# A change to a kernel

A Trainium2 kernel in raw Bass. Each change is traced through the code before it is run; then its result is given, and at the end why.

## The inputs

From the reference program:

~~~python
D_MODEL = 1024
BATCH = 1
SEQ = 512
DEPTH = 2
DEC_BATCH = 8
DEC_SEQ = 1
PAST_LEN = 256
PAGE_SIZE = 128
N_A = DEPTH // 2
N_B = DEPTH - N_A
HEAD_DIM = 64
N_HEADS = D_MODEL // (2 * HEAD_DIM)
QK_DIM = N_HEADS * 2 * HEAD_DIM
V_DIM = N_HEADS * 2 * HEAD_DIM
D_FF = ((8 * D_MODEL // 3 + 255) // 256) * 256
CONV_WIDTH = 31
ROPE_THETA = 10000.0
Q_BLOCK = 128
EPS = 1e-6
LAMBDA_STD = 0.1
kernel_name = "yoco_conformer_diffattn_step"
_drawn_inputs = setup_inputs
def setup_inputs(seed: int = 0) -> dict:
    key = jax.random.key(seed)
    ks = jax.random.split(key, 32)
    n_pages = PAST_LEN // PAGE_SIZE
    n_pool = (DEC_BATCH * n_pages * 5) // 4
    f32 = jnp.float32
    nrm = lambda k, shape, s: jax.random.normal(k, shape, f32) * s
    gain = lambda k, shape: 1.0 + 0.02 * jax.random.normal(k, shape, f32)
    page_table = jax.random.permutation(ks[5], n_pool)[:DEC_BATCH * n_pages]
    page_table = page_table.reshape(DEC_BATCH, n_pages).astype(jnp.int32)
    return {
        "x_prompt": nrm(ks[0], (BATCH, SEQ, D_MODEL), 1.0),
        "x_sample": nrm(ks[1], (DEC_BATCH, DEC_SEQ, D_MODEL), 1.0),
        "state_conv": nrm(ks[2], (N_A, DEC_BATCH, CONV_WIDTH - 1, D_MODEL), 0.5),
        "cache_k": nrm(ks[3], (n_pool, PAGE_SIZE, N_HEADS, 2 * HEAD_DIM), 1.0),
        "cache_v": nrm(ks[4], (n_pool, PAGE_SIZE, N_HEADS, 2 * HEAD_DIM), 1.0),
        "page_table": page_table,
        "norm_ffn": gain(ks[6], (DEPTH, 2, D_MODEL)),
        "ffn_w_in": nrm(ks[7], (DEPTH, 2, D_MODEL, 2 * D_FF), D_MODEL ** -0.5),
        "ffn_w_out": nrm(ks[8], (DEPTH, 2, D_FF, D_MODEL), D_FF ** -0.5),
        "norm_mix": gain(ks[9], (DEPTH, D_MODEL)),
        "conv_w_in": nrm(ks[10], (N_A, D_MODEL, 2 * D_MODEL), D_MODEL ** -0.5),
        "conv_b_in": nrm(ks[11], (N_A, 2 * D_MODEL), 0.02),
        "conv_dw": nrm(ks[12], (N_A, CONV_WIDTH, D_MODEL), CONV_WIDTH ** -0.5),
        "conv_dw_b": nrm(ks[13], (N_A, D_MODEL), 0.02),
        "conv_ln_g": gain(ks[14], (N_A, D_MODEL)),
        "conv_ln_b": nrm(ks[15], (N_A, D_MODEL), 0.02),
        "conv_w_out": nrm(ks[16], (N_A, D_MODEL, D_MODEL), D_MODEL ** -0.5),
        "conv_b_out": nrm(ks[17], (N_A, D_MODEL), 0.02),
        "kv_norm": gain(ks[18], (D_MODEL,)),
        "w_kv": nrm(ks[19], (D_MODEL, QK_DIM + V_DIM), D_MODEL ** -0.5),
        "w_q": nrm(ks[20], (N_B, D_MODEL, QK_DIM), D_MODEL ** -0.5),
        "lambda_q1": nrm(ks[21], (N_B, HEAD_DIM), LAMBDA_STD),
        "lambda_k1": nrm(ks[22], (N_B, HEAD_DIM), LAMBDA_STD),
        "lambda_q2": nrm(ks[23], (N_B, HEAD_DIM), LAMBDA_STD),
        "lambda_k2": nrm(ks[24], (N_B, HEAD_DIM), LAMBDA_STD),
        "subln_g": gain(ks[25], (N_B, 2 * HEAD_DIM)),
        "w_o": nrm(ks[26], (N_B, V_DIM, D_MODEL), V_DIM ** -0.5),
        "norm_final": gain(ks[27], (D_MODEL,)),
    }
def setup_inputs(seed=0):
    import zlib
    import numpy as np
    out = dict(_drawn_inputs(seed))
    spreads = {}
    factors = {'norm_ffn': 3.76,
     'norm_mix': 2.667,
     'conv_b_in': 2.754,
     'conv_ln_g': 3.259,
     'conv_ln_b': 2.867,
     'kv_norm': 2.906,
     'lambda_q1': 4.077,
     'lambda_k1': 6.874,
     'subln_g': 41.346,
     'norm_final': 9.702,
     'conv_b_out': 5.392}
    for name, (base, spread) in spreads.items():
        noise = np.random.default_rng([zlib.crc32(name.encode()), seed]).standard_normal(out[name].shape)
        drawn = base * np.exp(spread * noise) if base else spread * noise
        out[name] = __import__('jax').numpy.asarray(drawn.astype(out[name].dtype))
    for name, factor in factors.items():
        out[name] = (out[name] * factor).astype(out[name].dtype)
    return out
~~~

## The kernel

This version passes the check below. Parts that the changes do not touch are left out, as marked.

~~~python
import math
from contextlib import ExitStack
import numpy as np
import concourse.bass as bass
from concourse import mybir
from concourse.alu_op_type import AluOpType as ALU
F32 = mybir.dt.float32
F32R = mybir.dt.float32r
BF16 = mybir.dt.bfloat16
I32 = mybir.dt.int32
ACT = mybir.ActivationFunctionType
AX = mybir.AxisListType
P = 128
D = 1024
KD = D // P
SEQ = 512
NS = 8
T = SEQ + NS
HALF = T // 2
FF = 2816
KF = FF // P
HEADS = 8
HD = 64
CW = 31
# ... lines 25 to 30 left out
LAM_INIT = 0.8 - 0.6 * math.exp(-0.3 * 1)
# ... lines 32 to 35 left out
PAIRS = KD // 2
# ... lines 37 to 39 left out
NEG = -1.0e30
# ... lines 41 to 48 left out
C_ID, C_ROT, C_MASK, C_PAIR, C_EVEN, C_ODD = 0, P, 2 * P, 3 * P, 3 * P + HD, 3 * P + HD + 1
NCST = C_ODD + 1
# ... lines 51 to 60 left out
        self.kind, self.tiles, self.chunks, self.weights, self.f, self.part = kind, tiles, chunks, weights, f, part
# ... lines 62 to 82 left out
        for part, n in enumerate(PARTS):
# ... lines 84 to 91 left out
    for ph in phases:
        ph.chunk0, ph.unit0, ph.pair0, ph.h0, ph.group0 = item, unit, pairs, h, group
# ... lines 94 to 103 left out
        if ph.kind in ("conv_in", "k", "q") or ph.kind == "up" and ph.part == 0:
            ph.set = sets
            sets += 1
        elif ph.kind in ("v", "up"):
# ... lines 108 to 111 left out
def trunk(nc, xT, vec_d, cst_d, rope_d, lam_d, stateT, state, cache_k, cache_v, pages, w_in, w_out, c_in, c_out,
# ... lines 113 to 116 left out
    for ph in phases:
        KIND.setdefault(ph.kind, []).append(ph)
    last_phase = phases[-1]
    with ExitStack() as ctx:
# ... lines 121 to 149 left out
        cst = place("cst", [P, NCST])
        ones_d = place("ones_d", [P, P])
        ident_b = place("ident_b", [P, P], BF16)
        mask_b = place("mask_b", [P, P], BF16)
# ... lines 154 to 156 left out
        sub_g = place("sub_g", [P, 1])
        lam_s = place("lam_s", [1, 8])
# ... lines 159 to 174 left out
        XG, HH, HL = where["xg_hi"][0], where["h_hi"][0], where["h_lo"][0]
# ... lines 176 to 183 left out
        lam_row, lam_prod = over(XG + 122720, 2080, [("lam_row", [1, 4, HD]), ("lam_prod", [1, 2, HD])])
# ... lines 185 to 230 left out
        ps_all = ctx.enter_context(nc.psum_tensor("ps_all", [P, 8, 512], F32))
# ... lines 232 to 234 left out
        ps_stat_up = ps_all[:, 6:8, 0:HALF]
# ... lines 236 to 258 left out
        inputs = sem("inputs")
        in_rope = [sem("in_rope_k"), sem("in_rope_q")]
        const_done = sem("const_done")
        mask_made = sem("mask_made")
        lam_step = sem("lam_step")
# ... lines 264 to 271 left out
        out_done = sem("out_done")
# ... lines 273 to 320 left out
        N_IN = 16 * 3
# ... lines 322 to 331 left out
        def opens(ph, g):
            return ph is phases[0] and g == 0
# ... lines 334 to 351 left out
        for ph in phases:
# ... lines 353 to 374 left out
        def raw_of(ph, s, width=KD * P):
# ... lines 376 to 394 left out
        def col(name, i):
            at = VEC[name] + i
            return vec[:, at:at + 1]
# ... lines 398 to 449 left out
        def store_pairs(engine, half, pairs):
            cols = slice(half * HALF, (half + 1) * HALF)
            for i in pairs:
                engine.wait_ge(final_done[half], 2 * i + 2)
                engine.dma_start(y_d[:, 2 * i:2 * i + 2, cols], x[:, 2 * i:2 * i + 2, cols]).then_inc(out_done, 16)
        @block.sync
        def _(sp):
            def load(ph, n):
# ... lines 458 to 495 left out
            sp.dma_start(cst[:, :], cst_d).then_inc(inputs, 16)
            sp.dma_start(lam_row[0:1, :, :], lam_d).then_inc(inputs, 16)
            sp.dma_start(pages_s[0:1, :], pages).then_inc(inputs, 16)
            for m in range(4):
                load_past(m)
            for ph in phases:
# ... lines 502 to 520 left out
                else:
                    if ph.kind == "up" and ph.part == 0 and ph.f == 1:
                        sp.wait_ge(h_ready, ph.h0)
                    if ph.kind == "up" and ph.part == 0 and ph.f == 3:
                        sp.wait_ge(chunk_used, ph.prev.chunk0 + 1)
                    for c in range(OPENING if ph is first else 0, n):
                        if ph.kind == "up" and ph.part == 0 and ph.f == 2 and c == 7:
                            sp.wait_ge(chunk_used, ph.chunk0)
                        load(ph, c)
                    if ph.kind == "up" and ph.part == 1 and ph.f == 0:
# ... lines 531 to 536 left out
            sp.wait_ge(out_done, N_OUT)
        @block.tensor
        def _(pe):
# ... lines 540 to 574 left out
            def opening(ph, i, pairs):
# ... lines 576 to 579 left out
                for j in pairs:
                    if i < 2:
                        pe.wait_ge(first_lo, 3 * j + 2 + i)
                    for q in range(2):
                        for half in range(2):
# ... lines 585 to 591 left out
                            for k, (w, m) in enumerate(((w_hi, hi), (w_hi, lo), (w_lo, hi))):
                                mm = nc.tensor.matmul(ps_all[:, bank, 0:HALF], w[:, ring, j * GW + q * P:j * GW + (q + 1) * P], m,
                                                      start=i % 2 == 0 and j == 0 and k == 0,
                                                      stop=i % 2 == 1 and j == PAIRS - 1 and k == 2)
                if pairs[-1] == PAIRS - 1:
                    mm.then_inc(chunk_used, 1)
            def product(ph, g, i, q, pairs=range(PAIRS)):
                n, room = first_item(ph, g) + i, rooms[ph.f]
                bank, ring = bank_of(ph, g, i) + q, n % RING
                if pairs[0] == 0 and q == 0:
# ... lines 602 to 604 left out
                    elif opens(ph, g - 1) and i < 4:
# ... lines 606 to 617 left out
                for j in pairs:
                    if opens(ph, g - 1) and i == 2:
                        pe.wait_ge(xg_ready, READY_BEFORE[ph.set] + j + 1)
                    elif g == 0 and ph.part == 0:
                        pe.wait_ge(xg_ready, READY_BEFORE[ph.set] + j + 1 + (SEGMENT_OF[i] if j == PAIRS - 1 else 0))
                    hi, lo = room.x_hi[:, j, STEPS_OF[i], :], room.x_lo[:, j, STEPS_OF[i], :]
                    for k, (w, m) in enumerate(((w_hi, hi), (w_hi, lo), (w_lo, hi))):
                        mm = nc.tensor.matmul(ps_all[:, bank, 0:HALF], w[:, ring, j * GW + q * P:j * GW + (q + 1) * P], m,
                                              start=j == 0 and k == 0, stop=j == PAIRS - 1 and k == 2)
                if pairs[-1] == PAIRS - 1 and q:
# ... lines 628 to 676 left out
            def turn_v(m):
# ... lines 678 to 682 left out
                for t in range(SEQ // P):
                    mm = nc.tensor.transpose(ps_all[:, 6, t * P:(t + 1) * P], t_gate[:, m % 2, t * P:(t + 1) * P],
                                             cst[:, C_ID:C_ID + P])
                mm.then_inc(v_turned, 1)
            def scores(s):
# ... lines 688 to 699 left out
                for c in range(2):
                    mm = nc.tensor.matmul(ps_all[:, 2 * (s % 2) + c, keys - P:keys], ident_b[:, :], mask_b[:, :],
                                          start=False, stop=True)
                mm.then_inc(scores_done, 1)
            def turn_a(s):
# ... lines 705 to 715 left out
                for k in range(s % (SEQ // P) + 1):
                    mm = nc.tensor.transpose(ps_all[:, 4, k * P:(k + 1) * P],
                                             at_n[:, s % 2, k * P:(k + 1) * P], cst[:, C_ID:C_ID + P])
# ... lines 719 to 728 left out
            def turn_o(h):
# ... lines 730 to 732 left out
                for t in range(SEQ // P):
                    mm = nc.tensor.transpose(ps_all[:, 7, t * P:(t + 1) * P], o_raw[h % 2][:, t, :], cst[:, C_ID:C_ID + P])
                mm.then_inc(o_turned, 1)
            def turn_q():
                pe.wait_ge(rope_done, 2 * KD - 1)
                pe.wait_ge(last_roped, 1)
                for h in range(HEADS):
                    mm = nc.tensor.transpose(ps_all[0:NS, 5 + 2 * (h // 4), h % 4 * P:(h % 4 + 1) * P],
                                             qT[:, h, SEQ:T] if h < HEADS - 1 else q_last[:, 2, :], cst[:, C_ID:C_ID + P])
                mm.then_inc(q_turned, 1)
            def sample_scores(n):
# ... lines 744 to 747 left out
                for g in range(NPG):
                    nc.tensor.matmul(ps_all[rows, SAMPLE_BANK[n], g * P:(g + 1) * P], s_dec[:, g, mine].rearrange("p b j -> p (b j)"),
                                     cst[:, C_ID:C_ID + P], start=True, stop=True)
                nc.tensor.matmul(ps_all[rows, SAMPLE_BANK[n], PAST:PAST + 1], z_dec[:, mine].rearrange("p b h c -> p (b h c)"),
                                 ones_d[:, 0:1], start=True, stop=True).then_inc(d_scores, 1)
            def turn_samples(n):
                rows, half = slice(n * HD, (n + 1) * HD), HD // 2
                pe.wait_ge(d_weights, n + 1)
                for g in range(NPG):
                    nc.tensor.matmul(ps_all[:, SAMPLE_BANK[n], g * HD:g * HD + half], p_dec[rows, g * P:(g + 1) * P],
                                     cst[rows, C_PAIR + n * half:C_PAIR + (n + 1) * half], start=True, stop=True)
                nc.tensor.matmul(ps_all[:, SAMPLE_BANK[n], 2 * HD:2 * HD + half], p_dec[rows, PAST:PAST + 1].broadcast_to([HD, P]),
                                 cst[rows, C_PAIR + n * half:C_PAIR + (n + 1) * half], start=True, stop=True).then_inc(d_turned, 1)
# ... lines 761 to 769 left out
            def attention():
                pe.wait_ge(in_kt, 16)
                pe.wait_ge(mask_made, 2)
                scores(0)
                pe.wait_ge(drained, Q0 + KD)
                nc.tensor.matmul(ps_all[:, 5, 0:NS], cst[:, C_ROT:C_ROT + P], t_gate[:, (KD - 1) % 2, SEQ:T], start=True, stop=True
# ... lines 776 to 804 left out
                for h in range(HEADS):
                    at_f, c = h % 4 * P, h // 4
                    rows = slice(c * HD, (c + 1) * HD)
                    mm = nc.tensor.matmul(ps_all[:, 4 + c, h % 4 * NS:(h % 4 + 1) * NS], av[rows, at_f:at_f + P],
                                          cst[rows, C_ID + c * HD + h:C_ID + (c + 1) * HD:HEADS], start=True, stop=True)
# ... lines 810 to 817 left out
                nc.tensor.matmul(ps_all[:, 4, 0:HD], inv[0:HD, 0:1].broadcast_to([HD, P]), cst[0:HD, C_ID:C_ID + HD],
# ... lines 819 to 823 left out
            for ph in phases:
# ... lines 825 to 833 left out
                def up():
                    for g in range(ph.groups):
                        if opens(ph, g):
                            for pairs in (range(2), range(2, PAIRS)):
                                for i in range(2):
                                    opening(ph, i, pairs)
                            opening(ph, 2, range(PAIRS))
                            opening(ph, 3, range(PAIRS))
                            continue
                        if g == 0 and ph.part == 0:
                            early, late = range(PAIRS - 1), range(PAIRS - 1, PAIRS)
# ... lines 845 to 852 left out
                        else:
                            for i in range(2):
                                for q in range(2):
                                    product(ph, g, i, q)
                                if i == 0 and opens(ph, g - 1):
                                    variance(sums, (first_copied, 2), ps_stat_up)
                        for i in range(2, ITEMS):
                            if i == 5 and g == 0 and fresh(ph):
                                variance(sums, (taken, sums_of(ph, g, 3)), ps_stat_up)
                            elif i == 3 and g == 0 and ph.part == 0 and ph.f == 2:
# ... lines 863 to 899 left out
                if ph is phases[1]:
                    pe.wait_ge(lam_step, 4)
                    nc.tensor.matmul(ps_all[:, 7, 300:301], ones_d[0:1, :], lam_s[0:1, 4:5], start=True, stop=True
                                     ).then_inc(lam_step, 1)
# ... lines 904 to 910 left out
        def _(act):
            def round_hi(n):
# ... lines 913 to 932 left out
                nc.scalar.activation(w_hi[:, n % RING, 0:width], src, ACT.Copy).then_inc(hi_made, 1)
            def step(n):
                if n + 2 < len(items):
                    round_hi(n + 2)
            def ahead(ph, g, c):
                step(ph.chunk0 + 4 * g + c)
            def copy_x(s, m):
                stage, apart = stage_of(s, m // 2), 2 if s == 0 else 1
                if m % 2 == 0 and m >= 2 * apart:
                    act.wait_ge(xg_ready, READY_BEFORE[s] + m // 2 - apart + 1)
                to = stage[:, B11:B11 + 2, :] if m % 2 == 0 else stage[:, B21:B21 + 2, :]
                nc.scalar.activation(to, halves(x[:, m, :]), ACT.Copy, scale=gain(s, m)).then_inc(x_copied, 1)
            def combos_hi(s, j, first, end, sums, copies):
# ... lines 946 to 948 left out
                nc.scalar.activation(rooms[ffn_of(s)].x_hi[:, j, first:end, :], stage_of(s, j)[:, first:end, :], ACT.Copy
                                     ).then_inc(xg_hi_made, 1)
            def pair_hi(s, m):
                copy_x(s, m)
                pair_combos(s, m)
            def pair_combos(s, m):
                j = m // 2
                if s == 0:
                    if m % 2:
                        combos_hi(s, j, 0, PAIRS, 4, 2)
                elif j < PAIRS - 1:
                    if m % 2:
                        combos_hi(s, j, 0, 7, 4, 2)
                elif m % 2 == 0:
                    combos_hi(s, j, *SEGMENTS[0], 0, 1)
                else:
                    combos_hi(s, j, *SEGMENTS[1], 0, 2)
                    combos_hi(s, j, *SEGMENTS[2], 2, 2)
                    combos_hi(s, j, *SEGMENTS[3], 3, 2)
                    combos_hi(s, j, *SEGMENTS[4], 4, 2)
# ... lines 969 to 971 left out
            def root(stat, load=True):
                roots[0] += 1
                if load:
                    load_log_exp()
                act.wait_ge(var_done, roots[0])
                nc.scalar.activation(halves(rstd[:, :]), stat, ACT.Ln, bias=eps_c[:, 0:1]).then_inc(rooted, 1)
                act.wait_ge(rooted, 2 * roots[0] - 1)
                nc.scalar.activation(rstd[:, :], rstd[:, :], ACT.Exp, scale=-0.5).then_inc(rooted, 1)
            def first_square(m):
                if m >= 3:
                    act.wait_ge(summed, m - 1)
                nc.scalar.activation(sq[:, m % 2, :] if m else acc[:, :], x[:, m, :], ACT.Square).then_inc(squared, 1)
# ... lines 984 to 986 left out
            def first_pair(j):
                act.wait_ge(x_in[j], 16)
                room = rooms[0]
                for half, to in enumerate((room.x_hi[:, j, B11, :], b12_hi[:, j, :])):
                    nc.scalar.activation(to, x[:, 2 * j, half * HALF:(half + 1) * HALF], ACT.Copy, scale=gain(0, 2 * j)
                                         ).then_inc(first_hi, 1)
                nc.scalar.activation(room.x_hi[:, j, B21:B21 + 2, :], halves(x[:, 2 * j + 1, :]), ACT.Copy, scale=gain(0, 2 * j + 1)
                                     ).then_inc(first_hi, 1)
            first_pair(0)
            round_hi(0)
            first_pair(1)
# ... lines 998 to 1019 stand in the diff
                    act.wait_ge(gate_made, 2 * (ph.group0 + g))
                    if g == 0 and ph.part:
                        act.wait_ge(x_made, KD * (len(PARTS) * ph.f + ph.part))
                    elif g == 0 and ph.f == 2:
                        act.wait_ge(v_turned, KD)
                        act.wait_ge(vs_copied, KD)
                    b = bank_of(ph, g, 0)
                    nc.scalar.activation(t_gate[:, :, HALF:T], ps_all[:, b:b + 2, 0:HALF], ACT.Copy).then_inc(p1_copied, 1)
                def silu(g, cols=slice(0, T), made=2):
                    act.wait_ge(gate_made, 2 * (ph.group0 + g) + (1 if cols.start == 0 and made == 1 else 2))
                    nc.scalar.activation(t_act[:, :, cols], t_act[:, :, cols], ACT.Silu).then_inc(act_done, made)
                def hidden_hi(g, cols=slice(0, T), made=2):
                    act.wait_ge(h_made, 2 * (ph.group0 + g) + (1 if cols.start == 0 and made == 1 else 2))
                    if ph.f == 2 and ph.part == 0 and g == 0:
                        act.wait_ge(kv_out, N_KV_OUT)
                    nc.scalar.activation(rooms[ph.f].h_hi[:, 2 * g:2 * g + 2, cols], t_out[:, :, cols], ACT.Copy
                                         ).then_inc(h_hi_made, made)
                first, second, last = slice(0, HALF), slice(HALF, T), ph.groups - 1
                def copy_first(i):
                    to, scale = ((t_gate, 1.0), (rooms[0].up, -1.0))[i]
                    act.wait_ge(chunk_used, 2 * i + 2)
                    nc.scalar.activation(to[:, :, :].rearrange("p q (h c) -> p (q h) c", h=2), ps_all[:, 4 * i:4 * i + 4, 0:HALF],
                                         ACT.Copy, scale=scale).then_inc(first_copied, 1)
# ... lines 1043 to 1062 stand in the diff
                        elif not g and i == 5 and fresh(ph):
                            root(ps_stat_up)
                        elif g == last and i == 4:
# ... lines 1066 to 1072 stand in the diff
            def last_root():
                for half in range(2):
                    cols = slice(half * HALF, (half + 1) * HALF)
                    act.wait_ge(half_added, half + 1)
                    nc.scalar.activation(sq[:, 1, cols], x[:, KD - 1, cols], ACT.Square).then_inc(half_squared, 1)
                    act.wait_ge(half_var, half + 1)
                    nc.scalar.activation(rstd[:, cols], ps_stat[:, half, :], ACT.Ln, bias=eps_c[:, 0:1]).then_inc(half_rooted, 1)
                    act.wait_ge(half_rooted, 2 * half + 1)
                    nc.scalar.activation(rstd[:, cols], rstd[:, cols], ACT.Exp, scale=-0.5).then_inc(half_rooted, 1)
            def residual(ph):
                if not ph.final:
                    for c in range(ph.chunks):
                        step(ph.chunk0 + c)
# ... lines 1086 to 1090 left out
                for m in range(KD):
# ... lines 1092 to 1096 left out
                    if m == 0:
                        step(ph.chunk0)
                    if ph.kind == "down":
                        act.wait_ge(x_made, KD * (len(PARTS) * ph.f + ph.part) + m + 1)
# ... lines 1101 to 1105 left out
                    def following():
                        if m < KD - 1:
                            step(ph.chunk0 + m + 1)
                    if s in (2, 6):
                        if m == 0 and s == 2:
                            act.wait_ge(out_done, 16 * 2)
# ... lines 1112 to 1115 left out
                        else:
                            copy_x(s, m)
                            following()
                            pair_combos(s, m)
                            square()
                    else:
                        if s is not None:
                            nc.scalar.activation(at(xg_hi, m), at(x, m), ACT.Copy, scale=gain(s, m)).then_inc(xg_hi_made, 1)
                        square()
                        following()
            def conv_in(ph):
                def sigmoid(g, q):
                    act.wait_ge(drained, ph.unit0 + 4 * g + 2 * q + 1)
                    nc.scalar.activation(t_act[:, q, :], t_gate[:, q, :], ACT.Sigmoid, bias=col("b_in", KD + 2 * g + q)
                                         ).then_inc(act_done, 1)
                def diagonals(m, slot, first, count):
                    v, _, _ = shares(m)
                    for i in range(first, first + count):
                        nc.scalar.activation(diagonal(slot, i), cst[:, C_ID:C_ID + P], ACT.Copy,
                                             scale=col("dw", KD * (v + i) + m)).then_inc(diag_made, 1)
                def body(g):
                    for q in range(2):
# ... lines 1138 to 1140 left out
                        nc.scalar.activation(at(tail, m), glu[:, q, SEQ:CW - 1 + T], ACT.Copy)
# ... lines 1142 to 1144 left out
                        for i in range(count):
                            j = v + n + i
                            nc.scalar.activation(products[q][i], glu[:, q, j:j + SEQ], ACT.Copy, scale=col("dw", KD * j + m)
# ... lines 1148 to 1168 left out
                act.dma_start(conv_d, tail[:, :, :]).then_inc(out_done, 16)
                root(ps_stat)
                for m in range(KD):
                    act.wait_ge(ln_scaled, m + 1)
                    nc.scalar.activation(t_act[:, m % 2, :], t_gate[:, m % 2, :], ACT.Silu, scale=col("ln_g", m),
                                         bias=col("ln_b", m)).then_inc(ln_done, 1)
                    act.wait_ge(ln_done, m + 1)
                    nc.scalar.activation(h_hi[:, MIX + m, :], t_act[:, m % 2, :], ACT.Copy).then_inc(h_hi_made, 1)
# ... lines 1177 to 1195 left out
            def store_v(m):
                act.wait_ge(v_turned, m + 1)
                nc.scalar.activation(v_tok[:, m, :], ps_all[:, 6, :], ACT.Copy).then_inc(v_copied, 1)
# ... lines 1199 to 1201 left out
            def v(ph):
                for c in range(KD):
                    step(ph.chunk0 + c)
                    if c == 0:
# ... lines 1206 to 1208 left out
                        copy_x(4, 0)
                        continue
                    copy_x(4, c)
                    if c == 1:
                        act.wait_ge(k_out, N_K_OUT)
                    if c < KD - 1:
                        pair_combos(4, c)
                        store_v(c - 1)
                    else:
                        store_v(c - 1)
                        pair_combos(4, c)
                for i in range(2):
                    step(ph.next.chunk0 + i)
            def attention():
                def exps(s):
# ... lines 1224 to 1229 left out
                    for c in range(2):
                        e = nc.scalar.activation(pr[:, s % 2, c, 0:keys], ps_all[:, 2 * (s % 2) + c, 0:keys], ACT.Exp,
# ... lines 1232 to 1234 left out
                def copy_q():
                    act.wait_ge(q_turned, 1)
                    for i in range(2):
                        nc.scalar.activation(q_row[:, i * SEQ:(i + 1) * SEQ], ps_all[0:NS, 5 + 2 * i, :], ACT.Copy
# ... lines 1239 to 1241 left out
                def head_hi(h):
                    act.wait_ge(o_turned, h + 1)
                    nc.scalar.activation(h_hi[:, MIX + h, 0:SEQ], ps_all[:, 7, :], ACT.Copy, scale=sub_g[:, 0:1]
                                         ).then_inc(o_hi_made, 1)
                def set_diagonals(s):
# ... lines 1247 to 1251 left out
                    for c, ident in ((0, cst[:, C_ID:C_ID + P]), (1, ident_l[:, :])):
                        nc.scalar.activation(at_n[:, s % 2, c * P:(c + 1) * P], ident, ACT.Copy,
# ... lines 1254 to 1257 left out
                for s in range(STEPS + 1):
# ... lines 1259 to 1263 left out
                    if 1 <= s <= STEPS:
# ... lines 1265 to 1268 left out
                        nc.scalar.activation(o_raw[h % 2][:, t, :], o_t, ACT.Copy).then_inc(o_taken, 1)
                    if s < STEPS:
                        keys = (s % 4 + 1) * P
                        act.wait_ge(aT_done, s + 1)
                        nc.scalar.activation(aT[:, s % 2, 0:keys], ps_all[:, 4, 0:keys], ACT.Copy
                                             ).then_inc(aT_copied, 1)
                        set_diagonals(s + 1)
                    if s - 1 in SCORES_AT:
# ... lines 1277 to 1279 left out
                        nc.scalar.activation(p_dec[rows, :], ps_all[rows, SAMPLE_BANK[n], 0:PAST + 1], ACT.Exp, bias=mx_s[rows, 1:2],
# ... lines 1281 to 1285 left out
                nc.scalar.activation(h_hi[:, MIX:KF, SEQ:T], dec_n[:, :].rearrange("p (h b) -> p h b", h=HEADS),
                                     ACT.Copy, scale=sub_g[:, 0:1]).then_inc(o_hi_made, 1)
# ... lines 1288 to 1291 left out
            for ph in phases:
                if fresh(ph) and ph.kind != "up":
                    root(ps_stat, load=ph.kind != "q")
# ... lines 1295 to 1309 left out
        def _(dve):
# ... lines 1311 to 1328 left out
            def step(n):
                if n + 2 < len(items):
                    split_lo(n + 2)
            def ahead(ph, g, c):
                step(ph.chunk0 + 4 * g + c)
# ... lines 1334 to 1347 left out
            def combos_lo(s, j, first, end, count):
                dve.wait_ge(xg_hi_made, READY_BEFORE[s] + count)
                room = rooms[ffn_of(s)]
                nc.vector.tensor_tensor(room.x_lo[:, j, first:end, :], stage_of(s, j)[:, first:end, :], room.x_hi[:, j, first:end, :],
                                        ALU.subtract).then_inc(xg_ready, 1)
            def pair_sums(s, m):
                j = m // 2
                if m % 2 == 0:
                    combine_x(s, j, N1)
                else:
                    for what in (T3, N2, T4):
                        combine_x(s, j, what)
            def pair_before_lo(s, m):
                if m and m % 2 == 0:
                    combos_lo(s, m // 2 - 1, 0, 7, m // 2)
            def pair_lo(s, m):
                j = m // 2
                if j < PAIRS - 1:
                    return
                if m % 2 == 0:
                    combos_lo(s, j, *SEGMENTS[0], PAIRS)
                else:
                    for i in range(1, len(SEGMENTS)):
                        combos_lo(s, j, *SEGMENTS[i], PAIRS + i)
# ... lines 1372 to 1394 left out
            def first_sum(m):
                dve.wait_ge(squared, m + 1)
                if m >= 2:
                    dve.wait_ge(summed, m)
                nc.vector.tensor_tensor(acc[:, :], acc[:, :], sq[:, m % 2, :], ALU.add).then_inc(summed, 2 if m == 1 else 1)
            first_pair(0)
            split_lo(0)
            first_pair(1)
# ... lines 1403 to 1424 stand in the diff
                                        ).then_inc(lam_step, 1)
            def spread_lambda():
                dve.wait_ge(lam_step, 5)
                link(nc.vector.tensor_scalar(neglam[:, :], ps_all[:, 7, 300:301], float(D), None, ALU.mult))
                nc.vector.scalar_tensor_tensor(pairco[:, :], cst[:, C_ODD:C_ODD + 1], neglam[:, :], cst[:, C_EVEN:C_EVEN + 1],
                                               ALU.mult, ALU.add)
            def past_taps(m):
                dve.wait_ge(in_past, 64 * (m // 4 + 1))
                w = vec[:, VEC["dw"] + m:VEC["dw"] + m + KD * (CW - 2) + 1:KD]
                link(nc.vector.tensor_tensor(weighed[:, :, :], past[m % 4], w.unsqueeze(2).broadcast_to([P, CW - 1, NS]), ALU.mult))
                to = state_sum[:, m, :]
                nc.vector.tensor_reduce(to, weighed[:, :, :].rearrange("p j b -> p b j"), AX.X, ALU.add).then_inc(state_added, 1)
                dve.wait_ge(state_added, m + 1)
                nc.vector.tensor_scalar(to, to, col("dw_b", m), None, ALU.add).then_inc(state_ready, 1)
            def up(ph):
# ... lines 1440 to 1462 left out
                def gate(g, cols=slice(0, T), made=2):
                    if opens(ph, g):
# ... lines 1465 to 1470 left out
                def hidden(g, cols=slice(0, T), made=2):
                    dve.wait_ge(act_done, ph.pair0 + 2 * g + (1 if cols.start == 0 and made == 1 else 2))
                    dve.wait_ge(h_hi_made, ph.h0 + 2 * g)
                    if opens(ph, g):
# ... lines 1475 to 1477 left out
                    nc.vector.scalar_tensor_tensor(t_out[:, :, cols], room.up[:, :, cols], -1.0, t_act[:, :, cols], ALU.mult, ALU.mult
                                                   ).then_inc(h_made, made)
                def hidden_lo(g, cols=slice(0, T), made=2):
                    dve.wait_ge(h_hi_made, ph.h0 + 2 * g + (1 if cols.start == 0 and made == 1 else 2))
                    nc.vector.tensor_tensor(room.h_lo[:, 2 * g:2 * g + 2, cols], t_out[:, :, cols],
                                            room.h_hi[:, 2 * g:2 * g + 2, cols], ALU.subtract).then_inc(h_ready, made)
                last = ph.groups - 1
                for g in range(ph.groups):
# ... lines 1486 to 1498 stand in the diff
                        if opens(ph, g - 1):
                            rms(ps_stat_up)
                        else:
                            gate_second(g - 1)
                        gate(g - 1)
                    step(n + 1)
# ... lines 1505 to 1510 stand in the diff
                    gate_first(g)
                    if g:
                        hidden_lo(g - 1)
                    step(n + 3)
                    if g == last:
                        gate(g, first, 1)
                    step(n + 4)
                    thirds(g)
                    step(n + 5)
# ... lines 1520 to 1523 left out
                    if g == 0 and fresh(ph):
                        rms(ps_stat_up)
                    step(n + 6)
# ... lines 1527 to 1550 left out
            def last_gain(ph, m):
                dve.wait_ge(squared, SQUARES_BEFORE[ph.kind, ph.f] + m + 1)
                nc.vector.tensor_scalar(at(x, m), at(x, m), col("final", m), None, ALU.mult).then_inc(gained, 1)
            def last_tiles(half):
# ... lines 1555 to 1563 left out
                nc.vector.scalar_tensor_tensor(x[:, m, cols], x[:, m, cols], col("final", m), r, ALU.mult, ALU.mult
                                               ).then_inc(final_done[half], 1)
            def residual(ph):
                key = (ph.kind, ph.f)
                s = SET_AFTER[key]
                for m in range(KD):
# ... lines 1570 to 1579 left out
                    if m == 0 or not ph.final:
                        step(n)
# ... lines 1582 to 1587 left out
                    elif ph.kind == "conv_out":
                        nc.vector.scalar_tensor_tensor(halves(xm), unit[m % 2], col("b_out", m), halves(xm), ALU.add, ALU.add
# ... lines 1590 to 1592 left out
                    if ph.f == 0 and ph.kind == "down" and ph.part < 2 and m < 4:
                        past_taps(4 * ph.part + m)
# ... lines 1595 to 1598 left out
                    if s in (2, 6):
                        pair_before_lo(s, m)
                        if m % 2:
                            pair_sums(s, m)
                        if m < KD - 1:
                            step(n + 1)
                        if m % 2 == 0:
                            pair_sums(s, m)
                        pair_lo(s, m)
                    else:
                        if s is not None:
                            x_lo(s, m)
                        if m < KD - 1:
                            step(n + 1)
# ... lines 1613 to 1617 left out
            def taps(m, q, between):
                chains = (conv[:, m, 0:SEQ], conv_b[:, :])
                for j in range(shares(m)[0]):
# ... lines 1621 to 1623 left out
                    w = col("dw", KD * j + m)
                    out = chains[j % 2]
                    if j == 0:
                        i = nc.vector.tensor_scalar(out, src, w, col("dw_b", m), ALU.mult, ALU.add)
# ... lines 1628 to 1639 left out
            def conv_in(ph):
                link(nc.vector.memset(glu[:, :, 0:CW - 1], 0.0))
# ... lines 1642 to 1645 left out
                def body(g):
                    for q in range(2):
# ... lines 1648 to 1653 left out
                        nc.vector.scalar_tensor_tensor(glu[:, q, CW - 1:CW - 1 + T], t_out[:, q, :], col("b_in", m), t_act[:, q, :],
# ... lines 1655 to 1664 left out
                        nc.vector.scalar_tensor_tensor(cs, glu[:, q, CW - 1 + SEQ:CW - 1 + T], col("dw", KD * (CW - 1) + m),
# ... lines 1666 to 1728 left out
            def v(ph):
                for m in range(KD):
                    def sums():
                        pair_before_lo(4, m)
                        pair_sums(4, m)
                        pair_lo(4, m)
                    step(ph.chunk0 + m)
# ... lines 1736 to 1746 left out
            def attention(ph, sine):
                def maxima(s):
                    keys = (s % 4 + 1) * P
                    dve.wait_ge(scores_done, s + 1)
                    nc.vector.tensor_reduce(nmx[:, s % 2, :], ps_all[:, 2 * (s % 2):2 * (s % 2) + 2, 0:keys], AX.X, ALU.max,
# ... lines 1752 to 1772 left out
                def sample_maxima(n):
                    rows = slice(n * HD, (n + 1) * HD)
                    dve.wait_ge(d_scores, n + 1)
                    nc.vector.tensor_reduce(mx_s[rows, 1:2], ps_all[rows, SAMPLE_BANK[n], 0:PAST + 1], AX.X, ALU.max, negate=True).then_inc(d_max, 1)
# ... lines 1777 to 1782 left out
                def take_weights(n):
# ... lines 1784 to 1786 left out
                    half, step = HD // 2, HD + HEADS
                    for g in range(NPG):
                        first = (n * BATCH * step - n * HD, n * HD)
                        to = at_dec[g][:, first[0]:first[0] + BATCH * step].rearrange("p (b c) -> p b c", c=step)
# ... lines 1791 to 1807 left out
                def reduce(i):
                    b, g = divmod(i, NPG)
                    dve.wait_ge(kprod_done, i + 1)
                    nc.vector.tensor_reduce(s_dec[:, g, b, :], kprod[:, :].rearrange("p (j d) -> p j d", d=HD), AX.X,
# ... lines 1812 to 1824 left out
                def head_lo(h):
                    dve.wait_ge(o_hi_made, h + 1)
                    nc.vector.scalar_tensor_tensor(h_lo[:, MIX + h, 0:SEQ], ps_all[:, 7, :], sub_g[:, 0:1], h_hi[:, MIX + h, 0:SEQ],
                                                   ALU.mult, ALU.subtract).then_inc(o_lo_made, 1)
                nc.vector.tensor_scalar(ident_l[:, :], cst[:, C_ID:C_ID + P], neglam[:, 0:1], None, ALU.mult).then_inc(ident_made, 1)
# ... lines 1830 to 1878 left out
                nc.vector.scalar_tensor_tensor(h_lo[:, MIX:KF, SEQ:T], dec_n[:, :].rearrange("p (h b) -> p h b", h=HEADS),
                                               sub_g[:, 0:1], h_hi[:, MIX:KF, SEQ:T], ALU.mult, ALU.subtract).then_inc(o_lo_made, 1)
# ... lines 1881 to 2042 left out
def kernel(**inputs):
# ... lines 2044 to 2054 left out
    cst = np.concatenate([np.eye(P, dtype=f32), rot, np.where(i[None, :] > i[:, None], NEG, 0.0).astype(f32),
# ... lines 2056 to 2091 left out
~~~

## The check

Each version is built for the chip and then run in the instruction-level simulator with its race detector on. The run must end, and the outputs must be finite and agree with the reference within bounds. A version can fail by a data race, a semaphore race, a deadlock, NaN or inf, wrong values, a read of memory that it has not written, or a refusal by the build. The simulator fills memory that was never written with NaN and refuses most reads of bytes that still belong to an earlier tile.

## Change 1, to the kernel above

~~~diff
--- before.py
+++ after.py
@@ -998,22 +998,18 @@
             round_hi(1)
             first_pair(2)
             first_pair(3)
-            def first_work(i):
-                if i < 2:
-                    for m in range(4 * i, 4 * i + 4):
-                        copy_x(0, m)
-                    pair_combos(0, 4 * i + 1)
-                    pair_combos(0, 4 * i + 3)
-                    if i:
-                        for m in range(KD):
-                            first_square(m)
-                elif i == 2:
-                    act.wait_ge(inputs, N_IN)
-                    nc.scalar.activation(ident_b[:, :], cst[:, C_ID:C_ID + P], ACT.Copy).then_inc(mask_made, 1)
-                    nc.scalar.activation(mask_b[:, :], cst[:, C_MASK:C_MASK + P], ACT.Copy).then_inc(mask_made, 1)
-                    act.wait_ge(lam_step, 2)
-                    nc.scalar.activation(lam_s[0:1, 2:4], lam_s[0:1, 0:2], ACT.Exp).then_inc(lam_step, 1)
-                    act.dma_start(new_state_d, state[:, 1:CW - 1, :]).then_inc(out_done, 16)
+            def four_tiles(i):
+                for m in range(4 * i, 4 * i + 4):
+                    copy_x(0, m)
+                pair_combos(0, 4 * i + 1)
+                pair_combos(0, 4 * i + 3)
+            def small_constants():
+                act.wait_ge(inputs, N_IN)
+                nc.scalar.activation(ident_b[:, :], cst[:, C_ID:C_ID + P], ACT.Copy).then_inc(mask_made, 1)
+                nc.scalar.activation(mask_b[:, :], cst[:, C_MASK:C_MASK + P], ACT.Copy).then_inc(mask_made, 1)
+                act.wait_ge(lam_step, 2)
+                nc.scalar.activation(lam_s[0:1, 2:4], lam_s[0:1, 0:2], ACT.Exp).then_inc(lam_step, 1)
+                act.dma_start(new_state_d, state[:, 1:CW - 1, :]).then_inc(out_done, 16)
             def up(ph):
                 def copy_p1(g):
                     act.wait_ge(chunk_used, first_item(ph, g) + 1)
@@ -1043,20 +1039,29 @@
                 for g in range(ph.groups):
                     if opens(ph, g):
                         step(0)
-                        first_work(0)
+                        four_tiles(0)
                         step(1)
+                        four_tiles(1)
+                        step(2)
                         copy_first(0)
-                        step(2)
-                        first_work(1)
+                        for m in range(KD):
+                            first_square(m)
                         step(3)
                         copy_first(1)
-                        first_work(2)
-                        root(ps_stat_up)
+                        step(4)
+                        root(ps_stat_up, load=False)
+                        small_constants()
                         continue
                     for i in range(ITEMS):
-                        if g or i > 1 or ph.part or ph.f != 2:
+                        third = ph.f == 2 and ph.part == 0
+                        after_first = opens(ph, g - 1)
+                        if third and g == 1 and i == 1:
+                            silu(g - 1)
+                        if not (third and g == 0 and i < 2 or after_first and i == 0):
                             step(first_item(ph, g) + i)
-                        if g and i == 1:
+                        if after_first and i == 1:
+                            copy_p1(g)
+                        if g and i == 1 and not third:
                             silu(g - 1)
                         elif g and i == 2:
                             hidden_hi(g - 1)
@@ -1066,7 +1071,7 @@
                             silu(g, first, 1)
                         elif g == last and i == 6:
                             hidden_hi(g, first, 1)
-                        if i == 1:
+                        if i == 1 and not after_first:
                             copy_p1(g)
                 silu(last, second, 1)
                 hidden_hi(last, second, 1)
@@ -1403,22 +1408,18 @@
             split_lo(1)
             first_pair(2)
             first_pair(3)
-            def first_work(i):
-                if i < 2:
-                    for m in range(4 * i, 4 * i + 4):
-                        pair_sums(0, m)
-                    for j in range(2 * i, 2 * i + 2):
-                        combos_lo(0, j, 0, PAIRS, j + 1)
-                    if i:
-                        for m in range(1, KD):
-                            first_sum(m)
-                elif i == 2:
-                    dve.wait_ge(inputs, N_IN)
-                    nc.vector.tensor_tensor(lam_prod[0:1, :, :], lam_row[0:1, 0:4:2, :], lam_row[0:1, 1:4:2, :], ALU.mult
-                                            ).then_inc(lam_step, 1)
-                    dve.wait_ge(lam_step, 1)
-                    nc.vector.tensor_reduce(lam_s[0:1, 0:2], lam_prod[0:1, :, :], AX.X, ALU.add).then_inc(lam_step, 1)
-                    nc.vector.tensor_scalar(sub_g[:, :], col("sub", 0), 1.0 - LAM_INIT, None, ALU.mult)
+            def four_tiles(i):
+                for m in range(4 * i, 4 * i + 4):
+                    pair_sums(0, m)
+                for j in range(2 * i, 2 * i + 2):
+                    combos_lo(0, j, 0, PAIRS, j + 1)
+            def lambda_products():
+                dve.wait_ge(inputs, N_IN)
+                nc.vector.tensor_tensor(lam_prod[0:1, :, :], lam_row[0:1, 0:4:2, :], lam_row[0:1, 1:4:2, :], ALU.mult
+                                        ).then_inc(lam_step, 1)
+                dve.wait_ge(lam_step, 1)
+                nc.vector.tensor_reduce(lam_s[0:1, 0:2], lam_prod[0:1, :, :], AX.X, ALU.add).then_inc(lam_step, 1)
+                nc.vector.tensor_scalar(sub_g[:, :], col("sub", 0), 1.0 - LAM_INIT, None, ALU.mult)
             def lambda_sum():
                 dve.wait_ge(lam_step, 3)
                 nc.vector.tensor_scalar(lam_s[0:1, 4:5], lam_s[0:1, 3:4], lam_s[0:1, 2:3], LAM_INIT, ALU.subtract, ALU.subtract
@@ -1486,13 +1487,14 @@
                     n = first_item(ph, g)
                     if opens(ph, g):
                         step(0)
-                        first_work(0)
+                        four_tiles(0)
                         step(1)
+                        four_tiles(1)
                         step(2)
-                        first_work(1)
+                        for m in range(1, KD):
+                            first_sum(m)
                         step(3)
-                        first_work(2)
-                        lambda_sum()
+                        lambda_products()
                         continue
                     step(n)
                     if g:
@@ -1505,6 +1507,8 @@
                     if g:
                         hidden(g - 1)
                     step(n + 2)
+                    if opens(ph, g - 1):
+                        lambda_sum()
                     if ph.f == 2 and ph.part == 0 and g == 0:
                         dve.wait_ge(v_turned, KD)
                         dve.wait_ge(vs_copied, KD)
~~~

### Trace

1. The diff, in order.
 - Scalar hunk 1: `first_work` becomes `four_tiles(i)` (`x_copied`, `xg_hi_made`) and `small_constants()` (`inputs`, `mask_made`, `lam_step`, `out_done`, buffers `ident_b`, `mask_b`, `lam_s`). The squares move to the caller.
 - Scalar hunk 2: in the opening group, both `four_tiles` and `step(2)` precede `copy_first(0)`; `step(4)` is added; `root(ps_stat_up, load=False)` precedes `small_constants()`. In the item loop, `third` and `after_first` decide where `step`, `copy_p1` and `silu(g - 1)` run.
 - Scalar hunk 3: the later `copy_p1` gains `not after_first`.
 - Vector hunk 1: `first_work` splits into `four_tiles` and `lambda_products`.
 - Vector hunk 2: `four_tiles(1)` precedes `step(2)`, and `lambda_sum()` leaves the opening.
 - Vector hunk 3: `lambda_sum()` runs after `step(n + 2)` when `opens(ph, g - 1)`.

2. Can the two `four_tiles` block each other? In set 0, `apart` is 2, so `copy_x(0, 4)` waits for one `xg_ready` and `copy_x(0, 6)` for two. Vector's `four_tiles(0)` runs `combos_lo` for j = 0 and 1 after `xg_hi_made` 1 and 2, both made by ScalarE's `four_tiles(0)`. Vector's `step(1)` in between is `split_lo(3)`, and ScalarE issues `round_hi(3)` before its own `four_tiles(1)`. Nothing printed turns back.

3. Does delaying `copy_first(0)` starve TensorE? Openings 0 and 1 fill banks 0 to 3 with inputs from `first_pair`; openings 2 and 3 fill banks 4 to 7. `copy_first(0)` waits for `chunk_used` 2 and reads banks 0 to 3, and `copy_first(1)` waits for 4 and reads banks 4 to 7. Openings 0 and 1 need no copy. The printed part of `product` names `elif opens(ph, g - 1) and i < 4`, whose wait body is left out. It exists for the bank reuse and is not altered.

4. Is any rounding repeated or lost? The opening now calls `step` 0, 1, 2, 3, 4, making chunks 2 to 6. Group 1 starts at item 4; at i = 0 `after_first` is true and the step is skipped, and i = 1 calls `step(5)`. Numbers 4, 5, 6 follow once each. VectorE calls 0 to 3, then `step(n)` with n = 4, which is also once each. For `third`, g = 0, i = 0 and 1 are skipped as before. The counts agree.

5. Does `round_hi(6)` before `root` close a cycle? It may need an old ring slot. The opening frees chunks 0 to 3, and freeing chunk 4 takes only item 0 of group 1, which TensorE issues before `variance(sums, (first_copied, 2), ps_stat_up)`. Neither relies on the root. RING itself is left out, but slots up to chunk 4 free without it.

6. Lambda chain: `lambda_products` raises `lam_step` to 1 and then 2. ScalarE, after `root`, waits for 2 and raises it to 3. VectorE reaches `lambda_sum` in group 1 and waits for 3. Before it come `rms(ps_stat_up)` and `gate(0)`, and the root they need is issued ahead of `small_constants`. `hidden(0)` also precedes `lambda_sum`; it needs `silu(0)`, which ScalarE issues at i = 1 after `small_constants` and `copy_p1(1)`. The `lam_step` values 4 and 5 keep single producers, since TensorE waits for 4 at `phases[1]`.

7. Moved reads: `lam_row` and `lam_prod` are read at the same point after VectorE's `step(3)`. `ident_b` and `mask_b` are written after the `inputs` wait and TensorE waits `mask_made` 2. `load=False` drops `load_log_exp()`, whose body is left out; the ScalarE page of the Trainium skill (ScalarE: Activation LUTs) says a back-end pass puts a table load before every activation that needs one. `eps_c` is not among the tensors of the `inputs` loads shown on the sync queue, so the moved `inputs` wait is not evidently its guard; its writer is left out.

8. `copy_p1(1)` before `silu(0)`: `copy_p1(1)` waits for `chunk_used` 5 and `gate_made` 2. `gate(0)` on VectorE gives the latter before `step(n + 1)`. It writes `t_gate[:, :, HALF:T]`, while `silu(0)` works in `t_act`. No dependence on `silu(0)` shows up.

9. Now `silu(g - 1)` when `third` is true (`ph.f == 2 and ph.part == 0`). At g = 0 nothing is due. At g = 1, i = 1, the new line `if third and g == 1 and i == 1:` calls `silu(0)` before its step, and `if g and i == 1 and not third:` does not repeat it. VectorE's `gate(0)` precedes its `step(n + 1)`, so this earlier place is safe.

10. What happens at g = 2 in that phase? The first condition asks for g == 1 and fails. The second asks for `not third` and fails. The remaining arms are i = 2 (`hidden_hi(g - 1)`), `not g` with i = 5, and g == `last` with i = 4 or 6. None calls `silu(1)`. The old line `if g and i == 1:` did. The call after the loop, `silu(last, second, 1)`, and the i = 4 arm cover only `last`.

11. Does the phase have a group 2? KF = 22 tiles and each group handles two, so an FFN has 11 groups shared among PARTS. The values of PARTS are left out. The code distinguishes parts 0 and 1 (`ph.part < 2`), so there are at least two. Two parts average 5.5 groups, three 3.67 and four 2.75; only a part 0 of at most two groups would escape. That escape cannot be excluded, but it needs an uneven or fine split.

12. With three or more groups: VectorE at g = 2 runs `hidden(1)`, which waits `act_done` for `ph.pair0 + 2*1 + 2` = pair0 + 4. ScalarE has given pair0 + 2 from `silu(0)`. ScalarE at g = 2, i = 2 enters `hidden_hi(1)`, waiting for `h_made` at `2 * (group0 + 1) + 2`, which comes only from VectorE's `hidden(1)`. ScalarE cannot proceed to any later `silu` and VectorE cannot proceed to any later gate. Both queues stand, and TensorE then runs out of rounded weights.

13. Weighing. The opening rearrangement closes in steps 2 to 8. The missing `silu(1)` in the third FFN's first part stops the run on every schedule, provided that part has more than two groups, and it stops before any wrong value could be stored. The forecast is a hang, with the residual doubt resting on PARTS.

Verdict before the run: it deadlocks (chance of passing: 14 in 100).

### Result

The version deadlocked.

~~~text
DeadlockException: Deadlock detected!
simulate(): machine quiescent with 5 timeline(s) still parked — deadlock:
  Core 0: ACT waits for DVE, DVE waits for ACT.
  Core 0: ACT is stuck at I-19412 (EventSemaphore, just before kernel.py:1031): h_made (Sem123) is 46 and must be >= 48. DVE I-22879 (TensorScalarPtr, kernel.py:1479) would add 2, but comes 2 instructions after I-22877, where DVE is stuck; 26 more instructions would add to it.
  Core 0: DVE is stuck at I-22877 (EventSemaphore, just before kernel.py:1479): act_done (Sem135) is 54 and must be >= 56. ACT I-19421 (Activation, kernel.py:1026) would add 1, but comes 6 instructions after I-19412, where ACT is stuck; 25 more instructions would add to it.
  Core 0: PL is stuck at I-25145 (EventSemaphore, just before kernel.py:1924): raw_full6 (Sem106) is 208 and must be >= 224. SP I-597 (DMACopy, kernel.py:462) would add 16, but comes 7 instructions after I-583, where SP is stuck; 9 more instructions would add to it.
  Core 0: SP is stuck at I-583 (DMACopy, kernel.py:464): weights_ready (Sem132) is 257 and must be >= 259. DVE I-22881 (TensorTensor, kernel.py:1332) would add 1, but comes 3 instructions after I-22877, where DVE is stuck; 199 more instructions would add to it.
  Core 0: PE is stuck at I-10524 (EventSemaphore, just before kernel.py:625): weights_ready (Sem132) is 257 and must be >= 258. DVE I-22881 (TensorTensor, kernel.py:1332) would add 1, but comes 3 instructions after I-22877, where DVE is stuck; 199 more instructions would add to it.
~~~

## Trying a fix

Step 10 found it. ACT at `h_made` 46 of 48 is `hidden_hi(1)`; DVE at `act_done` 54 of 56 is `hidden(1)` without `silu(1)`. The repair limits the exclusion to g == 1, which the earlier call serves. PL, SP and PE wait behind them.

~~~diff
--- before.py
+++ after.py
@@ -1062,5 +1062,5 @@
                         if after_first and i == 1:
                             copy_p1(g)
-                        if g and i == 1 and not third:
+                        if g and i == 1 and not (third and g == 1):
                             silu(g - 1)
                         elif g and i == 2:
~~~

`silu(1)` returns to its old place, after the step and before `copy_p1(2)`, and adds the 2 that lift `act_done` from 54 to 56. `silu(0)` still runs once, early. The last group's halves are untouched, so no count is doubled. The opening and the lambda chain were already passed without a reported race. What remains is a value fault or a later fault that the stop hid, which looks unlikely. Chance of passing: 88 in 100.

The patched version passed the check.

The run confirms that restoring `silu(1)` ends the deadlock and that nothing it hid fails the check; the patched version was not run on a chip. The patch cures the fault with one guard. It brings back only the wait on `gate_made` inside the restored `silu(1)`, adds no other, and gives up no part of the change: `silu(0)` stays ahead of its step, and later groups take their old place. No other printed guard drops a call in this way.

## Why change 1 failed

The deciding rule comes from the code and the message: a wait never passes when each increment it still needs is missing or stands behind a wait that is itself stuck on this one. Before the change, `if g and i == 1:` issued `silu(g - 1)` in every group after the first, whatever the phase. These are the kernel's own semaphore waits, so a chip would hang too (not run).

The trace in hindsight. The forecast was right. Steps 10 and 12 decided it, and both hold.

Step 11 rested on the left-out PARTS, and its doubt is settled. This part has more than two groups, likely three, since the next `act_done` adder gives 1, as `silu(g, first, 1)` in the last group does, and stands only 6 instructions after ACT's stop (the 1 alone would not show it, as every whole-width `silu` from `silu(1)` on is missing inside this part's loop). Steps 3, 5 and 7 also leaned on left-out lines (a wait body, RING, `load_log_exp`, the writer of `eps_c`). The run got past the opening, and the patched version, which differs from the failing one only in the guard, passed, so none of them fails the check.

To carry over. When a call in a loop is moved earlier for one iteration of a special phase, check that the guard which suppresses the old call covers exactly that iteration and not the whole phase. Count the calls for a trip after the special one against the waits on the other engine.
